# A change to a kernel

A Trainium2 kernel in Tile. Each change is traced through the code before it is run; then its result is given, and at the end why.

## The inputs

From the reference program:

~~~python
D_MODEL = 2048
BATCH = 1
SEQ = 256
DEPTH = 1
HEAD_DIM = 128
N_HEADS = D_MODEL // HEAD_DIM
N_HEADS_FOX = N_HEADS // 2
N_HEADS_DIL = N_HEADS - N_HEADS_FOX
D_FOX = N_HEADS_FOX * HEAD_DIM
D_DIL = N_HEADS_DIL * HEAD_DIM
D_MIX = D_FOX + D_DIL
SPLIT_SIZES = (D_FOX, D_FOX, D_FOX, N_HEADS_FOX, D_DIL, D_DIL, D_DIL)
SPLIT_POINTS = tuple(int(s) for s in np.cumsum(SPLIT_SIZES)[:-1])
N_IN = int(sum(SPLIT_SIZES))
D_FF = 4 * D_MODEL
Q_BLOCK = 128
DIL_PATTERNS = ((128, 1), (512, 4), (2048, 16))
DIL_BLOCK = 128
REL_BUCKETS = 32
REL_MAX_DISTANCE = 2048
NORM_EPS = 1e-6
NEG_INF = -1e30
kernel_name = "hymba_fox_dilated_hybrid"
_drawn_inputs = setup_inputs
def setup_inputs(seed: int = 0) -> dict:
    key = jax.random.key(seed)
    ks = jax.random.split(key, 12)
    f32 = jnp.float32
    return {
        "x": jax.random.normal(ks[0], (BATCH, SEQ, D_MODEL), f32),
        "norm1_g": 1.0 + 0.02 * jax.random.normal(ks[1], (DEPTH, D_MODEL), f32),
        "w_in": jax.random.normal(ks[2], (DEPTH, D_MODEL, N_IN), f32) * D_MODEL ** -0.5,
        "forget_b": jax.random.uniform(ks[3], (DEPTH, N_HEADS_FOX), f32, 1.0, 4.0),
        "rel_bias": 0.5 * jax.random.normal(ks[4], (REL_BUCKETS, N_HEADS_DIL), f32),
        "outnorm_a_g": 1.0 + 0.02 * jax.random.normal(ks[5], (DEPTH, D_FOX), f32),
        "outnorm_b_g": 1.0 + 0.02 * jax.random.normal(ks[6], (DEPTH, D_DIL), f32),
        "w_out": jax.random.normal(ks[7], (DEPTH, D_MIX, D_MODEL), f32) * D_MIX ** -0.5,
        "norm2_g": 1.0 + 0.02 * jax.random.normal(ks[8], (DEPTH, D_MODEL), f32),
        "w_mlp_in": jax.random.normal(ks[9], (DEPTH, D_MODEL, D_FF), f32) * D_MODEL ** -0.5,
        "w_mlp_out": jax.random.normal(ks[10], (DEPTH, D_FF, D_MODEL), f32) * D_FF ** -0.5,
        "final_norm_g": 1.0 + 0.02 * jax.random.normal(ks[11], (D_MODEL,), f32),
    }
def setup_inputs(seed=0):
    import zlib
    import numpy as np
    out = dict(_drawn_inputs(seed))
    spreads = {}
    factors = {'outnorm_a_g': 5.104, 'outnorm_b_g': 5.101, 'norm2_g': 3.784, 'final_norm_g': 2.908}
    for name, (base, spread) in spreads.items():
        noise = np.random.default_rng([zlib.crc32(name.encode()), seed]).standard_normal(out[name].shape)
        drawn = base * np.exp(spread * noise) if base else spread * noise
        out[name] = __import__('jax').numpy.asarray(drawn.astype(out[name].dtype))
    for name, factor in factors.items():
        out[name] = (out[name] * factor).astype(out[name].dtype)
    return out
~~~

## The kernel

This version passes the check below.

~~~python
import math
from contextlib import ExitStack
import numpy as np
import concourse.bass as bass
import concourse.tile as tile
from concourse import mybir
from concourse._compat import with_exitstack
from concourse.masks import make_identity
F32 = mybir.dt.float32
F32R = mybir.dt.float32r
BF16 = mybir.dt.bfloat16
AF = mybir.ActivationFunctionType
ALU = mybir.AluOpType
PSUM = bass.MemoryType.PSUM
DRAM = bass.MemoryType.DRAM
P = 128
D_MODEL = 2048
SEQ = 256
TB = SEQ // P
HD = 128
NH = 8
D_GRP = NH * HD
D_FF = 4 * D_MODEL
KT = D_MODEL // P
CW = 512
EPS = 1e-6
NEG = -1e30
BIG = 3e38
N_BUCKETS = 32
REL_MAX = 2048
PATTERNS = ((128, 1), (512, 4), (2048, 16))
RW = 3 * P
QSCALE = HD ** -0.5
LEAD = 3
LINE, NEAR, FAR = 64, 8, 56
TURNED = "qku"
WARM, WARM2 = 8, 1
def _constants():
    i = np.arange(P)
    upto = (i[:, None] <= i[None, :]).astype(np.float32)
    after = (i[:, None] > i[None, :]).astype(np.float32)
    tri = np.where(i[None, :] <= i[:, None], 0.0, NEG).astype(np.float32)
    head = (i[:, None] % 32 == np.arange(NH)[None, :]).astype(np.float32)
    pack = np.concatenate([after, -upto, np.zeros((P, P), np.float32), tri, head], axis=1)
    dist = np.arange(RW) - 127
    d = np.maximum(dist, 0)
    exact = N_BUCKETS // 2
    df = np.maximum(d.astype(np.float32), np.float32(1.0))
    large = exact + (
        np.log(df / np.float32(exact)) / np.float32(math.log(REL_MAX / exact)) * np.float32(N_BUCKETS - exact)
    ).astype(np.int32)
    bucket = np.where(d < exact, d, np.minimum(large, N_BUCKETS - 1))
    count = np.zeros(RW, np.int64)
    for window, dil in PATTERNS:
        count += (dist >= 0) & (dist % dil == 0) & (dist <= window)
    pick = np.zeros((N_BUCKETS + 1, RW), np.float32)
    pick[bucket, np.arange(RW)] = 1.0
    pick[N_BUCKETS] = np.where(count > 0, np.log(np.maximum(count, 1)), NEG)
    return np.ascontiguousarray(pack), pick
@with_exitstack
def kernel_body(
    ctx: ExitStack,
    tc: tile.TileContext,
    x: bass.AP,
    norm1_g: bass.AP,
    w_in: bass.AP,
    forget_b: bass.AP,
    rel_bias: bass.AP,
    outnorm_a_g: bass.AP,
    outnorm_b_g: bass.AP,
    w_out: bass.AP,
    norm2_g: bass.AP,
    w_mlp_in: bass.AP,
    w_mlp_out: bass.AP,
    final_norm_g: bass.AP,
    pack: bass.AP,
    pick: bass.AP,
    out: bass.AP,
):
    nc = tc.nc
    x2d = x.rearrange("b (t p) d -> p (b t) d", p=P)
    o2d = out.rearrange("b (t p) d -> p (b t) d", p=P)
    w_in, w_out, w_up, w_down = w_in[0], w_out[0], w_mlp_in[0], w_mlp_out[0]
    lead_in = ctx.enter_context(tc.tile_pool(name="lead_in", bufs=1))
    one = ctx.enter_context(tc.tile_pool(name="one", bufs=1))
    two = ctx.enter_context(tc.tile_pool(name="two", bufs=2))
    wraw = ctx.enter_context(tc.tile_pool(name="wraw", bufs=4))
    wsplit = ctx.enter_context(tc.tile_pool(name="wsplit", bufs=LEAD + 1))
    wide = ctx.enter_context(tc.tile_pool(name="wide", bufs=1))
    few = ctx.enter_context(tc.tile_pool(name="few", bufs=1))
    psum = ctx.enter_context(tc.tile_pool(name="psum", bufs=2, space=PSUM))
    dram = ctx.enter_context(tc.tile_pool(name="dram", bufs=1, space=DRAM))
    ctx.enter_context(tc.manual_schedule())
    chunks = []
    HALF = D_GRP // 2
    q_a, k_a, v_a = 0, D_GRP, 2 * D_GRP
    q_b, k_b, v_b = (3 * D_GRP + NH + i * D_GRP for i in range(3))
    groups = [(v_a, q_a, k_a, 1, 0), (v_a, q_a, k_a, 0, 0), (v_b, q_b, k_b, 0, 1), (v_b, q_b, k_b, 1, 1)]
    for g, (vc, qc, kc, half, kind) in enumerate(groups):
        for what, c0 in (("q", qc), ("v", vc), ("k", kc)):
            cols = CW + NH if (g == 0 and what == "v") else CW
            chunks.append((what, g, w_in, 0, c0 + half * HALF, cols, KT))
    for kind in range(2):
        for c in range(D_MODEL // CW):
            chunks.append(("o", (kind, c), w_out, kind * D_GRP, c * CW, CW, D_GRP // P))
    ROUNDS = D_FF // D_MODEL
    for r in range(ROUNDS):
        for c in range(4):
            chunks.append(("u", (r, c), w_up, 0, r * D_MODEL + c * CW, CW, KT))
        for c in range(4):
            chunks.append(("d", (r, c), w_down, r * D_MODEL, c * CW, CW, KT))
    steps, last_slot = [], {}
    for ci, (what, key, w, r0, c0, cols, kts) in enumerate(chunks):
        for s in range(kts // 2):
            steps.append((ci, s))
        last_slot[what, key] = 2 * len(steps) - 1
    raws, splits, forget_w = {}, {}, {}
    def load(i):
        if i >= len(steps) or steps[i][1] % 2 or (steps[i][0], steps[i][1] // 2) in raws:
            return
        ci, s = steps[i]
        _, _, w, r0, c0, cols, _ = chunks[ci]
        t = wraw.tile([P, 4, CW + NH], F32, name="raw")
        src = w[r0 + s * 256:r0 + s * 256 + 512, c0:c0 + cols].rearrange("(k p) c -> p k c", p=P)
        raws[ci, s // 2] = t
        if i == 0:
            return t, src
        n = 2 if i == 2 else 4
        for k in range(0, 4, n):
            nc.sync.dma_start(t[:, k:k + n, :cols], src[:, k:k + n])
    def split(i, j0=0, n=2):
        if i >= len(steps):
            return
        if j0:
            return split_rows(i, j0, n)
        ci, s = steps[i]
        t = raws[ci, s // 2][:, 2 * (s % 2):2 * (s % 2) + 2, :]
        if ci == len(chunks) - 1 and s < 4:
            hi, lo = (a[:, 4 * s:4 * s + 4, :].rearrange("p (k j) s -> p k (j s)", k=2) for a in (aT_hi, aT_lo))
        else:
            b = FAR if chunks[ci][0] in TURNED else NEAR
            hi, lo = (
                wsplit.tile([P, 2 * CW + LINE], F32R, name=n)[:, b:b + 2 * CW].rearrange("p (j c) -> p j c", j=2)
                for n in ("whi", "wlo")
            )
        if chunks[ci][5] > CW:
            f = wsplit.tile([P, 2, 2 * NH], F32R, name="wf")
            fh, fl = f[:, :, :NH], f[:, :, NH:]
            nc.gpsimd.tensor_copy(fh, t[:, :, CW:])
            nc.gpsimd.tensor_tensor(fl, t[:, :, CW:], fh.bitcast(F32), op=ALU.subtract)
            forget_w[i] = f
        splits[i] = (hi, lo)
        split_rows(i, j0, n)
    def split_rows(i, j, n):
        ci, s = steps[i]
        hi, lo = (a[:, j:j + n, :] for a in splits[i])
        t = raws[ci, s // 2][:, 2 * (s % 2) + j:2 * (s % 2) + j + n, :CW]
        nc.scalar.activation(hi, t, AF.Copy)
        nc.vector.tensor_tensor(lo, t, hi.bitcast(F32), op=ALU.subtract)
    xs = one.tile([P, TB, D_MODEL], F32, name="xs")
    grow = one.tile([48, P], F32, name="grow")
    ident = one.tile([P, P], F32, name="ident")
    zeros = two.tile([P, CW], F32, name="nat")
    warm = zeros[:, :CW // 2].bitcast(BF16)
    half_t = few.tile([P, TB], F32, name="half_t")
    ones = few.tile([P, 1], F32, name="ones")
    nc.vector.memset(zeros[:, :CW // 2], 0.0)
    nc.vector.memset(half_t, -0.5)
    nc.vector.memset(ones, 1.0)
    make_identity(nc, ident)
    def load_x(c0, c1):
        nc.sync.dma_start(xs[:, :, c0 * P:c1 * P], x2d[:, :, c0 * P:c1 * P])
    raw0, src0 = load(0)
    nc.sync.dma_start(raw0[:, 0, :CW], src0[:, 0, :])
    load_x(0, 2)
    nc.sync.dma_start(grow[0:16], norm1_g[0].rearrange("(k p) -> k p", p=P))
    nc.sync.dma_start(raw0[:, 1, :CW], src0[:, 1, :])
    load_x(2, 4)
    nc.sync.dma_start(raw0[:, 2:4, :CW], src0[:, 2:4, :])
    for c in range(1, 4):
        load_x(4 * c, 4 * c + 4)
        load(2 * c)
    fb = few.tile([P, NH], F32, name="fb")
    relx = few.tile([N_BUCKETS + 1, NH], F32, name="relx")
    nc.vector.memset(relx, 1.0)
    pk = few.tile([P, 4 * P + NH], F32, name="pk")
    pick_sb = two.tile([P, RW], F32, name="pr")[:N_BUCKETS + 1]
    def small_loads():
        for g, r0, r1 in ((norm2_g, 16, 32), (outnorm_a_g, 32, 40), (outnorm_b_g, 40, 48)):
            nc.sync.dma_start(grow[r0:r1], g[0].rearrange("(k p) -> k p", p=P))
        nc.sync.dma_start(fb, bass.AP(tensor=forget_b.tensor, offset=forget_b.offset, ap=[[0, P], [1, NH]]))
        nc.sync.dma_start(relx[:N_BUCKETS], rel_bias)
        nc.sync.dma_start(pk, pack)
        nc.sync.dma_start(pick_sb, pick)
    mask = pk[:, 2 * P:4 * P]
    head = pk[:, 4 * P:]
    gcat = one.tile([P, TB, P], F32R, name="gcat")
    pw = psum.tile([P, 512], F32, name="sc")
    def idle_products(n):
        for _ in range(n):
            nc.tensor.matmul(pw, warm[:, :P], warm, start=True, stop=True)
    nc.scalar.activation(ones, ones, AF.Copy)
    gT = lead_in.tile([P, 96], F32, name="gT")[:, :48]
    def gains(k0, k1):
        p = psum.tile([P, 512], F32, name="tr")
        nc.tensor.transpose(p[:, :k1], grow[:k1], ident[:k1, :k1])
        nc.vector.tensor_copy(gT[:, k0:k1], p[:, k0:k1])
    wide.tile([P, NEAR], F32, name="ahead")
    aT_hi = wide.tile([P, KT, SEQ], F32R, name="aT_hi")
    aT_lo = wide.tile([P, KT, SEQ], F32R, name="aT_lo")
    def split_psum(hi, lo, src, scale=None):
        if scale is None:
            nc.scalar.activation(hi, src, AF.Copy)
            nc.vector.tensor_tensor(lo, src, hi.bitcast(F32), op=ALU.subtract)
        else:
            nc.scalar.activation(hi, src, AF.Copy, scale=scale)
            nc.vector.scalar_tensor_tensor(
                lo, src, scale, hi.bitcast(F32), op0=ALU.mult, op1=ALU.subtract
            )
    def to_features(kt0, gain, n=2):
        p = psum.tile([P, 512], F32, name="tr")
        for j in range(n):
            for t in range(TB):
                c = (kt0 + j) * P
                nc.tensor.transpose(p[:, j * SEQ + t * P:j * SEQ + (t + 1) * P], xs[:, t, c:c + P], ident)
        for j in range(n):
            kt = kt0 + j
            split_psum(aT_hi[:, kt, :], aT_lo[:, kt, :], p[:, j * SEQ:(j + 1) * SEQ], gT[:, gain + kt:gain + kt + 1])
    def rsqrt(dst, ssq, n):
        w = dst.shape[1]
        v = few.tile([P, TB], F32, name="rs_v", bufs=2)[:, :w]
        t = few.tile([P, TB], F32, name="rs_t", bufs=2)[:, :w]
        nc.vector.tensor_scalar(v, ssq, 1.0 / n, EPS, op0=ALU.mult, op1=ALU.add)
        nc.gpsimd.tensor_tensor(dst, v, half_t[:, :w], op=ALU.pow)
        nc.vector.tensor_tensor(t, dst, dst, op=ALU.mult)
        nc.vector.tensor_tensor(t, t, v, op=ALU.mult)
        nc.vector.tensor_scalar(t, t, -0.5, 1.5, op0=ALU.mult, op1=ALU.add)
        nc.vector.tensor_tensor(dst, dst, t, op=ALU.mult)
    ssq1 = few.tile([P, TB, 4], F32, name="ssq1")
    ssq1s = few.tile([P, TB], F32, name="ssq1s")
    rstd1 = few.tile([P, TB], F32, name="rstd1")
    def first_squares(t, c):
        unused = yT_hi[:, 2 * (4 * t + c):2 * (4 * t + c) + 2, :].rearrange("p k s -> p (k s)")
        xc = xs[:, t, c * CW:(c + 1) * CW]
        if t == 0:
            nc.scalar.activation(unused, xc, AF.Square, accum_out=ssq1[:, t, c:c + 1])
        else:
            nc.vector.tensor_tensor_reduce(unused, xc, xc, 1.0, 0.0, ALU.mult, ALU.add, ssq1[:, t, c:c + 1])
    def first_norm():
        nc.vector.tensor_reduce(ssq1s, ssq1, axis=mybir.AxisListType.X, op=ALU.add)
        rsqrt(rstd1, ssq1s, D_MODEL)
    accs = {}
    def operands(what, key):
        if what == "o":
            return yT_hi, yT_lo, key[0] * NH
        if what == "d":
            return hT_hi, hT_lo, 0
        return aT_hi, aT_lo, 0
    def product(acc, a, kt, t, w, j, cols, go, end):
        (ah, al, base), (hi, lo) = a, w
        xh, xl = (p[:, base + kt, t * P:(t + 1) * P] for p in (ah, al))
        nc.tensor.matmul(acc, xh, hi[:, j, cols], start=go, stop=False)
        nc.tensor.matmul(acc, xl, hi[:, j, cols], start=False, stop=False)
        nc.tensor.matmul(acc, xh, lo[:, j, cols], start=False, stop=end)
    def turned_product(ci, i, j, kt, kts):
        if kt == 0:
            accs[ci] = [psum.tile([P, CW], F32, name="acc", bufs=4) for _ in range(2)]
        hi, lo = splits[i]
        terms = ((hi, aT_hi), (hi, aT_lo), (lo, aT_hi))
        for b in range(4):
            acc = accs[ci][b // 2][:, b % 2 * SEQ:(b % 2 + 1) * SEQ]
            for n, (w, a) in enumerate(terms):
                nc.tensor.matmul(acc, w[:, j, b * P:(b + 1) * P], a[:, kt, :],
                                 start=kt == 0 and b % 2 == 0 and n == 0, stop=kt == kts - 1 and n == 2,
                                 skip_group_check=True)
    def products(i, j):
        ci, s = steps[i]
        what, key, _, _, _, cols, kts = chunks[ci]
        kt = 2 * s + j
        if what in TURNED:
            return turned_product(ci, i, j, kt, kts)
        if kt == 0:
            accs[ci] = [psum.tile([P, CW], F32, name="acc", bufs=4) for _ in range(TB)]
            if cols > CW:
                accs["f"] = psum.tile([P, 512], F32, name="sc")
        a = operands(what, key)
        go, end = kt == 0, kt == kts - 1
        for t in range(TB):
            product(accs[ci][t], a, kt, t, splits[i], j, slice(0, CW), go, end)
        if cols > CW:
            for n, part in enumerate(a[:2]):
                nc.tensor.matmul(accs["f"][:2 * NH, :SEQ], forget_w[i][:, j], part[:, kt, :],
                                 start=go and n == 0, stop=end and n == 1)
    side = {}
    def at(i, f, *a):
        side.setdefault(i, []).append((f, a))
    logf = few.tile([P, TB, NH], F32, name="logf")
    lf_hi, lf_lo = (
        two.tile([P, 3 * P], F32R, name=n)[:, :2 * P].rearrange("p (t q h) -> p t q h", t=TB, q=4)
        for n in ("p_hi", "p_lo")
    )
    nc.gpsimd.memset(lf_hi.bitcast(F32), 0.0)
    nc.gpsimd.memset(lf_lo.bitcast(F32), 0.0)
    fTs = []
    def drain_f():
        fTs.append(two.tile([P, CW], F32, name="nat")[:2 * NH, :SEQ])
        nc.vector.tensor_copy(fTs[0], accs.pop("f")[:2 * NH, :SEQ])
    def forget_gates():
        f = psum.tile([P, 512], F32, name="tr")
        for t in range(TB):
            nc.tensor.transpose(f[:, 2 * t * NH:2 * (t + 1) * NH], fTs[0][:, t * P:(t + 1) * P], ident[:2 * NH, :2 * NH])
        z = few.tile([P, TB, NH], F32, name="fz")
        e = few.tile([P, TB, NH], F32, name="fe")
        u = few.tile([P, TB, NH], F32, name="fu")
        d = few.tile([P, TB, NH], F32, name="fd")
        n = few.tile([P, TB, NH], F32, name="fn")
        for t in range(TB):
            for k, add in enumerate((fb, z[:, t, :])):
                nc.vector.scalar_tensor_tensor(
                    z[:, t, :], f[:, (2 * t + k) * NH:(2 * t + k + 1) * NH], rstd1[:, t:t + 1], add,
                    op0=ALU.mult, op1=ALU.add,
                )
        nc.scalar.activation(e, z, AF.Abs)
        nc.scalar.activation(e, e, AF.Exp, scale=-1.0)
        nc.vector.tensor_scalar(u, e, 1.0, None, op0=ALU.add)
        nc.vector.tensor_scalar(d, u, 1.0, None, op0=ALU.subtract)
        nc.vector.tensor_scalar(n, d, 0.0, None, op0=ALU.is_equal)
        nc.vector.tensor_tensor(d, d, n, op=ALU.add)
        nc.vector.reciprocal(d, d)
        nc.scalar.activation(u, u, AF.Ln)
        nc.vector.tensor_tensor(u, u, d, op=ALU.mult)
        nc.vector.tensor_tensor(u, u, n, op=ALU.add)
        nc.vector.tensor_tensor(u, u, e, op=ALU.mult)
        nc.vector.scalar_tensor_tensor(logf, z, 0.0, u, op0=ALU.min, op1=ALU.subtract)
        split_psum(lf_hi[..., :NH], lf_lo[..., :NH], logf[:, :, None, :].to_broadcast([P, TB, 4, NH]))
    gate_s = one.tile([P, SEQ], F32R, name="gate_s")
    gate_t = one.tile([P, SEQ], F32R, name="gate_t")
    def gate_sums():
        m = psum.tile([P, 512], F32, name="tr")
        for t in range(TB):
            for n, lf in enumerate((lf_hi, lf_lo)):
                nc.tensor.matmul(m[:, t * P:(t + 1) * P], lf[:, t].rearrange("p q h -> p (q h)"), gcat[:, t],
                                 start=n == 0, stop=n == 1)
        m = m[:, :SEQ]
        nc.scalar.activation(gate_t, m, AF.Copy)
        nc.vector.tensor_tensor(gate_s, m, gate_t.bitcast(F32), op=ALU.subtract)
        nc.scalar.activation(gate_t[32:64], gate_s[32:64].bitcast(F32), AF.Copy)
        nc.vector.tensor_scalar(gate_s[96:128], gate_s[96:128].bitcast(F32), -1.0, None, op0=ALU.mult)
        nc.vector.tensor_scalar(gate_s[64:96], gate_t[64:96].bitcast(F32), -1.0, None, op0=ALU.mult)
        nc.vector.memset(gate_s[:64].bitcast(F32), 1.0)
        nc.vector.memset(gate_t[64:128].bitcast(F32), 1.0)
    relT = one.tile([P, NH, SEQ], F32, name="relT")
    rel_d = dram.tile([NH, RW], F32, name="rel_d")
    def rel_row():
        p = psum.tile([P, 512], F32, name="sc")
        nc.tensor.matmul(p[:NH, :RW], relx, pick_sb, start=True, stop=True)
        row = two.tile([P, RW], F32, name="neg")[:NH]
        nc.vector.tensor_copy(row, p[:NH, :RW])
        nc.gpsimd.dma_start(rel_d, row)
    def rel_back():
        nc.gpsimd.dma_start(
            yT_lo[:, NH:, :].bitcast(F32), bass.AP(tensor=rel_d.tensor, offset=rel_d.offset, ap=[[1, P], [RW, NH], [1, SEQ]])
        )
    def rel_turn():
        back = yT_lo[:, NH:, :].bitcast(F32)
        nc.gpsimd.tensor_copy(relT, bass.AP(tensor=back.tensor, offset=back.offset + SEQ - 1,
                                            ap=[back.ap[0], back.ap[1], [-1, SEQ]]))
    qkv = {}
    yT_hi = wide.tile([P, 2 * NH, SEQ], F32R, name="big_hi")
    yT_lo = wide.tile([P, 2 * NH, SEQ], F32R, name="big_lo")
    def drain_v(g, ci):
        acc = accs.pop(ci)
        vh = one.tile([P, TB, CW], F32R, name="v_hi")
        vl = one.tile([P, TB, CW], F32R, name="v_lo")
        for t in range(TB):
            split_psum(vh[:, t, :], vl[:, t, :], acc[t], rstd1[:, t:t + 1])
        qkv[g, "v"] = (vh, vl)
    rows1 = one.tile([P, SEQ], F32, name="rows1")
    def first_norm_rows():
        d = two.tile([P, CW], F32, name="nat")
        square = d[:, SEQ:SEQ + P]
        nc.gpsimd.memset(square, 1.0)
        p = psum.tile([P, 512], F32, name="tr")
        for t in range(TB):
            nc.vector.tensor_scalar(d[:, t * P:(t + 1) * P], ident, rstd1[:, t:t + 1], None, op0=ALU.mult)
        nc.tensor.matmul(p[:, :SEQ], square, d[:, :SEQ], start=True, stop=True)
        nc.scalar.activation(rows1, p[:, :SEQ], AF.Copy)
    def drain_qk(g, what, ci, half):
        if half == 0:
            qkv[g, what] = [one.tile([P, 4, SEQ], F32R, name=what + n) for n in ("_hi", "_lo")]
        th, tl = qkv[g, what]
        acc = accs[ci][half]
        n = two.tile([P, CW], F32, name="nat")
        nc.vector.scalar_tensor_tensor(
            n.rearrange("p (h s) -> p h s", h=2), acc.rearrange("p (h s) -> p h s", h=2),
            QSCALE if what == "q" else 1.0, rows1[:, None, :].to_broadcast([P, 2, SEQ]),
            op0=ALU.mult, op1=ALU.mult,
        )
        split_psum(
            th[:, 2 * half:2 * half + 2, :].rearrange("p h s -> p (h s)"),
            tl[:, 2 * half:2 * half + 2, :].rearrange("p h s -> p (h s)"), n,
        )
    decay = {}
    def decay_of(hd):
        decay[hd] = two.tile([P, SEQ], F32R, name="gate_h", bufs=1)
        nc.gpsimd.tensor_scalar(
            decay[hd], gate_t.bitcast(F32), head[:, hd:hd + 1], 1.0, op0=ALU.mult, op1=ALU.mult
        )
    probs, turned = {}, {}
    def scores(g, h):
        half, kind = groups[g][3:]
        hd = half * 4 + h
        qh, ql = qkv[g, "q"]
        kh, kl = qkv[g, "k"]
        s = psum.tile([P, 512], F32, name="sc")
        terms = ((qh, kh), (qh, kl), (ql, kh))
        spans = ((0, 0, P), (1, P, 3 * P))
        for t, c0, c1 in spans:
            if kind == 0:
                nc.tensor.matmul(s[:, c0:c1], gate_s[:, t * P:(t + 1) * P], decay[hd][:, :c1 - c0],
                                 start=True, stop=False)
            for n, (q, k) in enumerate(terms):
                nc.tensor.matmul(
                    s[:, c0:c1], q[:, h, t * P:(t + 1) * P], k[:, h, :c1 - c0],
                    start=n == 0 and kind == 1, stop=n == 2,
                )
        decay.pop(hd, None)
        neg = two.tile([P, 3 * P], F32, name="neg")
        pr = two.tile([P, 3 * P], F32, name="pr")
        st = few.tile([P, 3, TB], F32, name="st", bufs=2)
        for t, c0, c1 in spans:
            add = (mask if kind == 0 else relT[:, hd])[:, SEQ - (c1 - c0):]
            nc.vector.tensor_tensor_reduce(
                neg[:, c0:c1], s[:, c0:c1], add, -1.0, BIG, ALU.add, ALU.min, st[:, 0, t:t + 1]
            )
        for t, c0, c1 in spans:
            nc.scalar.activation(
                pr[:, c0:c1], neg[:, c0:c1], AF.Exp, bias=st[:, 0, t:t + 1], scale=-1.0,
                accum_out=st[:, 1, t:t + 1],
            )
        nc.vector.reciprocal(st[:, 2, :], st[:, 1, :])
        for t, c0, c1 in spans:
            nc.vector.tensor_scalar(pr[:, c0:c1], pr[:, c0:c1], st[:, 2, t:t + 1], None, op0=ALU.mult)
        probs[g, h] = pr
    def turn_probs(g, h):
        pr = probs.pop((g, h))
        p = psum.tile([P, 512], F32, name="tr")
        for j in range(3):
            nc.tensor.transpose(p[:, j * P:(j + 1) * P], pr[:, j * P:(j + 1) * P], ident)
        ph = two.tile([P, 3 * P], F32R, name="p_hi")
        pl = two.tile([P, 3 * P], F32R, name="p_lo")
        split_psum(ph, pl, p[:, :3 * P])
        turned[g, h] = (ph, pl)
    sq = [one.tile([P, SEQ], F32, name=f"sq{k}") for k in range(2)]
    seen = [0, 0]
    def values(g, h):
        half, kind = groups[g][3:]
        hd = kind * NH + half * 4 + h
        vh, vl = qkv[g, "v"]
        ph, pl = turned.pop((g, h))
        y = psum.tile([P, 512], F32, name="sc")
        terms = ((vh, ph), (vh, pl), (vl, ph))
        for t, c0, c1, o0 in ((0, 0, SEQ, 0), (1, SEQ, 3 * P, P)):
            for n, (v, p) in enumerate(terms):
                nc.tensor.matmul(
                    y[:, o0:SEQ], v[:, t, h * P:(h + 1) * P], p[:, c0:c1],
                    start=t == 0 and n == 0, stop=t == 1 and n == 2,
                )
        first = seen[kind] == 0
        s = sq[kind] if first else two.tile([P, SEQ], F32, name="sqt", bufs=1)
        nc.scalar.activation(s, y[:, :SEQ], AF.Square)
        if not first:
            nc.gpsimd.tensor_tensor(sq[kind], sq[kind], s, op=ALU.add)
        split_psum(yT_hi[:, hd, :], yT_lo[:, hd, :], y[:, :SEQ], gT[:, 32 + hd:33 + hd])
        seen[kind] += 1
    rstdo = [few.tile([P, TB], F32, name=f"rstdo{k}") for k in range(2)]
    def group_norm(kind):
        p = psum.tile([P, 512], F32, name="tr")
        for t in range(TB):
            nc.tensor.matmul(p[:, t:t + 1], sq[kind][:, t * P:(t + 1) * P], ones, start=t == 0, stop=t == 1,
                             skip_group_check=True)
        rsqrt(rstdo[kind], p[:, :TB], D_GRP)
    ssq2 = few.tile([P, TB, 4], F32, name="ssq2")
    ssq2s = few.tile([P, TB], F32, name="ssq2s")
    rstd2 = few.tile([P, TB], F32, name="rstd2")
    rstd2sq = few.tile([P, TB], F32, name="rstd2sq")
    def drain_o(kind, c, ci):
        acc = accs.pop(ci)
        for t in range(TB):
            xc = xs[:, t, c * CW:(c + 1) * CW]
            nc.vector.scalar_tensor_tensor(xc, acc[t], rstdo[kind][:, t:t + 1], xc, op0=ALU.mult, op1=ALU.add)
            if kind == 1:
                unused = two.tile([P, CW], F32, name="nat")
                nc.scalar.activation(unused, xc, AF.Square, accum_out=ssq2[:, t, c:c + 1])
    def second_norm():
        nc.vector.tensor_reduce(ssq2s, ssq2, axis=mybir.AxisListType.X, op=ALU.add)
        rsqrt(rstd2, ssq2s, D_MODEL)
        nc.vector.tensor_tensor(rstd2sq, rstd2, rstd2, op=ALU.mult)
    hT_hi, hT_lo = yT_hi, yT_lo
    def drain_u(c, ci):
        acc = accs.pop(ci)
        for half in range(2):
            h = two.tile([P, CW], F32, name="nat")
            nc.scalar.activation(h, acc[half], AF.Relu)
            nc.vector.tensor_tensor(h, h, h, op=ALU.mult)
            k0 = 4 * c + 2 * half
            split_psum(
                hT_hi[:, k0:k0 + 2, :].rearrange("p k s -> p (k s)"),
                hT_lo[:, k0:k0 + 2, :].rearrange("p k s -> p (k s)"), h,
            )
    gf = relT.rearrange("p h s -> p (h s)")
    ssq3 = few.tile([P, TB, 5], F32, name="ssq3")
    ssq3s = few.tile([P, TB], F32, name="ssq3s")
    rstd3 = few.tile([P, TB], F32, name="rstd3")
    def load_gf():
        nc.sync.dma_start(
            gf, bass.AP(tensor=final_norm_g.tensor, offset=final_norm_g.offset, ap=[[0, P], [1, D_MODEL]])
        )
    def drain_d(r, c, ci):
        for t in range(TB):
            add_down(accs[ci][t], t, slice(c * CW, (c + 1) * CW), c if r == ROUNDS - 1 else None)
    def add_down(acc, t, cs, n):
        nc.vector.scalar_tensor_tensor(
            xs[:, t, cs], acc[:, :cs.stop - cs.start], rstd2sq[:, t:t + 1], xs[:, t, cs], op0=ALU.mult, op1=ALU.add
        )
        if n is not None:
            unused = two.tile([P, CW], F32, name="nat")
            unused, xc, total = unused[:, :cs.stop - cs.start], xs[:, t, cs], ssq3[:, t, n:n + 1]
            if cs.stop < D_MODEL:
                nc.scalar.activation(unused, xc, AF.Square, accum_out=total)
                put_gain(t, cs)
            else:
                nc.vector.tensor_tensor_reduce(unused, xc, xc, 1.0, 0.0, ALU.mult, ALU.add, total)
    def put_gain(t, cs):
        nc.vector.tensor_tensor(xs[:, t, cs], xs[:, t, cs], gf[:, cs], op=ALU.mult)
    def sum_before(t, n):
        s = ssq3s[:, t:t + 1]
        nc.vector.tensor_reduce(s, ssq3[:, t, :n], axis=mybir.AxisListType.X, op=ALU.add)
        nc.vector.tensor_scalar(s, s, D_MODEL * EPS, None, op0=ALU.add)
    def finish(t, n, cs):
        r, s = rstd3[:, t:t + 1], ssq3s[:, t:t + 1]
        v = few.tile([P, 1], F32, name="fi_v", bufs=2)
        u = few.tile([P, 1], F32, name="fi_u", bufs=2)
        ru = few.tile([P, 1], F32, name="fi_ru", bufs=2)
        nc.vector.tensor_scalar(v, ssq3[:, t, n:n + 1], s, 1.0 / D_MODEL, op0=ALU.add, op1=ALU.mult)
        nc.gpsimd.tensor_tensor(r, v, half_t[:, :1], op=ALU.pow)
        put_gain(t, cs)
        nc.vector.scalar_tensor_tensor(u, r, v, r, op0=ALU.mult, op1=ALU.mult)
        nc.vector.tensor_scalar(u, u, -0.5, 1.5, op0=ALU.mult, op1=ALU.add)
        nc.gpsimd.tensor_tensor(ru, r, u, op=ALU.mult)
        for c, (a, b) in enumerate(((0, 384), (384, 896), (896, 1408), (1408, 2048))):
            xc = xs[:, t, a:b]
            if c == 1:
                nc.scalar.activation(xc, xc, AF.Copy, scale=ru)
            else:
                nc.vector.tensor_scalar(xc, xc, r, u, op0=ALU.mult, op1=ALU.mult)
            nc.sync.dma_start(o2d[:, t, a:b], xc)
    def last_chunk(done):
        ci = len(chunks) - 1
        what, key, _, _, _, _, kts = chunks[ci]
        i0 = len(steps) - kts // 2
        c0 = D_MODEL - CW
        for t, a, b, n in ((0, 0, CW, 3), (1, 0, CW // 2, 3), (1, CW // 2, CW, 4)):
            acc = psum.tile([P, CW], F32, name="acc", bufs=4)
            for kt in range(kts):
                if t == 0 and kt % 2 == 0:
                    split(done + 1 + kt // 2)
                product(acc[:, :b - a], operands(what, key), kt, t, splits[i0 + kt // 2], kt % 2, slice(a, b),
                        kt == 0, kt == kts - 1)
                if t == 0:
                    run_side(2 * i0 + kt)
            if b == CW:
                sum_before(t, n)
            add_down(acc, t, slice(c0 + a, c0 + b), n)
            if b == CW:
                finish(t, n, slice(c0 + a, c0 + b))
    def run_side(n):
        for f, a in side.get(n, []):
            f(*a)
    for ci, (what, key, *_rest) in enumerate(chunks[:-1]):
        e = last_slot[what, key]
        if what == "v":
            at(e, drain_v, key, ci)
            if key == 0:
                at(e, drain_f)
                at(e + 2, forget_gates)
                at(e + 6, gate_sums)
                at(e + 4, rel_row)
                at(e + 5, rel_back)
                at(e + 55, rel_turn)
        elif what in "qk":
            late = 14 if what == "q" else 0
            at(e + late, drain_qk, key, what, ci, 0)
            at(e + late + 1, drain_qk, key, what, ci, 1)
            if what == "k":
                kind = groups[key][4]
                for h in range(4):
                    n = e + 6 + 4 * h
                    if kind == 0:
                        at(n - 3, decay_of, groups[key][3] * 4 + h)
                    at(n, scores, key, h)
                    at(n + 6, turn_probs, key, h)
                    at(n + 11, values, key, h)
                    if h == 3 and key % 2:
                        at(n + 13, group_norm, kind)
        elif what == "o":
            at(e, drain_o, *key, ci)
            if key[0] == 1:
                at(e + 2, to_features, 4 * key[1], 16)
                at(e + 3, to_features, 4 * key[1] + 2, 16)
                if key[1] == 3:
                    at(e + 4, second_norm)
        elif what == "u":
            at(e, drain_u, key[1], ci)
        else:
            at(e, drain_d, *key, ci)
            if key == (ROUNDS - 1, 0):
                at(e - 8, load_gf)
    idle_products(WARM)
    split(0, 0, 1)
    gains(0, 16)
    to_features(0, 0, 1)
    split(0, 1, 1)
    to_features(1, 0, 1)
    idle_products(WARM2)
    at(0, split, 1)
    at(0, to_features, 2, 0, 1)
    at(0, to_features, 3, 0, 1)
    for k in range(4, KT):
        at(k - 3, to_features, k, 0, 1)
    for i, n in enumerate((1, 3, 4, 6, 8, 10, 12, 13, 15)):
        at(n, split, i + 2)
    for c in range(4):
        for t in range(TB):
            at(3 * c + 4 + t, first_squares, t, c)
    at(9, small_loads)
    at(15, first_norm)
    at(19, first_norm_rows)
    at(20, gains, 16, 48)
    at(21, nc.vector.tensor_copy, gcat, pk[:, :2 * P].rearrange("p (t s) -> p t s", t=TB))
    ahead = 2 * LEAD + 1
    final = len(steps) - KT // 2
    upto = {final - 4: final, final - 3: final + 1, final - 2: final + 3, final - 1: final + 5}
    done = 10
    for i in range(final):
        if i:
            load(i + ahead)
        for k in range(done + 1, upto.get(i, i + LEAD) + 1):
            split(k)
            load(k + LEAD + 2)
            done = k
        for j in range(2):
            products(i, j)
            run_side(2 * i + j)
    last_chunk(done)
_INS = ['x', 'norm1_g', 'w_in', 'forget_b', 'rel_bias', 'outnorm_a_g', 'outnorm_b_g', 'w_out', 'norm2_g',
        'w_mlp_in', 'w_mlp_out', 'final_norm_g']
_OUTS = [((1, 256, 2048), 'float32')]
def kernel(**inputs):
    import numpy as _np
    import concourse.bacc as _bacc
    import concourse.tile as _tile
    from concourse import mybir as _mybir
    from concourse.bass_utils import run_bass_kernel_spmd as _run
    nc = _bacc.Bacc("TRN2", target_bir_lowering=False, num_devices=1)
    arrays, args = {}, []
    consts = dict(zip(("pack", "pick"), _constants()))
    for name in _INS + list(consts):
        a = _np.ascontiguousarray(consts[name] if name in consts else inputs[name])
        arrays[f"in_{name}_dram"] = a
        args.append(nc.dram_tensor(f"in_{name}_dram", a.shape, _mybir.dt.from_np(a.dtype), kind="ExternalInput").ap())
    for i, (shape, dtype) in enumerate(_OUTS):
        dt = _mybir.dt.from_np(_np.dtype(dtype))
        args.append(nc.dram_tensor(f"out_{i}_dram", shape, dt, kind="ExternalOutput").ap())
    with _tile.TileContext(nc) as tc:
        kernel_body(tc, *args)
    r = _run(nc, [arrays], core_ids=[0])
    got = tuple(r.results[0][f"out_{i}_dram"] for i in range(len(_OUTS)))
    return got[0]
~~~

## The check

Each version is built for the chip and then run in the instruction-level simulator with its race detector on. The run must end, and the outputs must be finite and agree with the reference within bounds. A version can fail by a data race, a semaphore race, a deadlock, NaN or inf, wrong values, a read of memory that it has not written, or a refusal by the build. The simulator fills memory that was never written with NaN and refuses most reads of bytes that still belong to an earlier tile. Tile gives a tile its slot at its first write; tiles of one tag take their slots in the order in which the code first writes them, while other ready work may be reordered; a deadlock over slots is found when the kernel is built. The race detector takes semaphore waits and drains, with what follows from them, as order. Queue order serves between TensorE's matmuls and transposes, except in the row-tile case below; on another engine it does not order a compute instruction's write after an earlier compute instruction's read, whatever the distance. It also counts as data races, when nothing orders them, two engines on one PSUM bank and 32-partition quadrant, reads included; two matmuls from different row tiles of one tiling mode into one bank and quadrant; and two Pool instructions in which different Q7 cores both read or both write the same 16 partitions, the cores being counted from each operand's start partition. A wait on an engine's compute instruction covers its earlier compute instructions. Most reads of SBUF or PSUM bytes last written under another tensor's name are refused, padding included.

## Change 1, to the kernel above

~~~diff
--- before.py
+++ after.py
@@ -41,7 +41,7 @@
     after = (i[:, None] > i[None, :]).astype(np.float32)
     tri = np.where(i[None, :] <= i[:, None], 0.0, NEG).astype(np.float32)
     head = (i[:, None] % 32 == np.arange(NH)[None, :]).astype(np.float32)
-    pack = np.concatenate([after, -upto, np.zeros((P, P), np.float32), tri, head], axis=1)
+    pack = np.concatenate([np.zeros((P, P), np.float32), tri, head, after, -upto], axis=1)
     dist = np.arange(RW) - 127
     d = np.maximum(dist, 0)
     exact = N_BUCKETS // 2
@@ -183,17 +183,19 @@
     fb = few.tile([P, NH], F32, name="fb")
     relx = few.tile([N_BUCKETS + 1, NH], F32, name="relx")
     nc.vector.memset(relx, 1.0)
-    pk = few.tile([P, 4 * P + NH], F32, name="pk")
+    pk = few.tile([P, 2 * P + NH], F32, name="pk")
+    sums = two.tile([P, CW], F32, name="nat")[:, :2 * P]
     pick_sb = two.tile([P, RW], F32, name="pr")[:N_BUCKETS + 1]
     def small_loads():
         for g, r0, r1 in ((norm2_g, 16, 32), (outnorm_a_g, 32, 40), (outnorm_b_g, 40, 48)):
             nc.sync.dma_start(grow[r0:r1], g[0].rearrange("(k p) -> k p", p=P))
         nc.sync.dma_start(fb, bass.AP(tensor=forget_b.tensor, offset=forget_b.offset, ap=[[0, P], [1, NH]]))
         nc.sync.dma_start(relx[:N_BUCKETS], rel_bias)
-        nc.sync.dma_start(pk, pack)
+        nc.sync.dma_start(pk, pack[:, :2 * P + NH])
+        nc.sync.dma_start(sums, pack[:, 2 * P + NH:])
         nc.sync.dma_start(pick_sb, pick)
-    mask = pk[:, 2 * P:4 * P]
-    head = pk[:, 4 * P:]
+    mask = pk[:, :2 * P]
+    head = pk[:, 2 * P:]
     gcat = one.tile([P, TB, P], F32R, name="gcat")
     pw = psum.tile([P, 512], F32, name="sc")
     def idle_products(n):
@@ -291,6 +293,9 @@
             for n, part in enumerate(a[:2]):
                 nc.tensor.matmul(accs["f"][:2 * NH, :SEQ], forget_w[i][:, j], part[:, kt, :],
                                  start=go and n == 0, stop=end and n == 1)
+    def settle():
+        p = psum.tile([P, 512], F32, name="tr")
+        nc.tensor.transpose(p[:, :P], ident, ident)
     side = {}
     def at(i, f, *a):
         side.setdefault(i, []).append((f, a))
@@ -402,7 +407,7 @@
         )
     decay = {}
     def decay_of(hd):
-        decay[hd] = two.tile([P, SEQ], F32R, name="gate_h", bufs=1)
+        decay[hd] = two.tile([P, SEQ], F32R, name="gate_h")
         nc.gpsimd.tensor_scalar(
             decay[hd], gate_t.bitcast(F32), head[:, hd:hd + 1], 1.0, op0=ALU.mult, op1=ALU.mult
         )
@@ -581,6 +586,7 @@
         e = last_slot[what, key]
         if what == "v":
             at(e, drain_v, key, ci)
+            at(e, settle)
             if key == 0:
                 at(e, drain_f)
                 at(e + 2, forget_gates)
@@ -589,20 +595,23 @@
                 at(e + 5, rel_back)
                 at(e + 55, rel_turn)
         elif what in "qk":
-            late = 14 if what == "q" else 0
-            at(e + late, drain_qk, key, what, ci, 0)
-            at(e + late + 1, drain_qk, key, what, ci, 1)
+            for half in range(2):
+                at(e + (2 + 5 * half if what == "q" else half), drain_qk, key, what, ci, half)
             if what == "k":
                 kind = groups[key][4]
-                for h in range(4):
-                    n = e + 6 + 4 * h
-                    if kind == 0:
-                        at(n - 3, decay_of, groups[key][3] * 4 + h)
-                    at(n, scores, key, h)
-                    at(n + 6, turn_probs, key, h)
-                    at(n + 11, values, key, h)
-                    if h == 3 and key % 2:
-                        at(n + 13, group_norm, kind)
+                for pair in range(2):
+                    n = e + 6 + 7 * pair
+                    for h in (2 * pair, 2 * pair + 1):
+                        if kind == 0:
+                            at(n - 3, decay_of, groups[key][3] * 4 + h)
+                        at(n, scores, key, h)
+                        at(n + 14, values, key, h)
+                    for h in (2 * pair, 2 * pair + 1):
+                        at(n + 7, turn_probs, key, h)
+                    if pair == 0 and key < 3:
+                        at(n, settle)
+                if key % 2:
+                    at(e + 29, group_norm, kind)
         elif what == "o":
             at(e, drain_o, *key, ci)
             if key[0] == 1:
@@ -614,6 +623,8 @@
             at(e, drain_u, key[1], ci)
         else:
             at(e, drain_d, *key, ci)
+            if key[1] == 3:
+                at(e, settle)
             if key == (ROUNDS - 1, 0):
                 at(e - 8, load_gf)
     idle_products(WARM)
@@ -637,7 +648,7 @@
     at(15, first_norm)
     at(19, first_norm_rows)
     at(20, gains, 16, 48)
-    at(21, nc.vector.tensor_copy, gcat, pk[:, :2 * P].rearrange("p (t s) -> p t s", t=TB))
+    at(18, nc.vector.tensor_copy, gcat, sums.rearrange("p (t s) -> p t s", t=TB))
     ahead = 2 * LEAD + 1
     final = len(steps) - KT // 2
     upto = {final - 4: final, final - 3: final + 1, final - 2: final + 3, final - 1: final + 5}
~~~

### Trace

1. The hunks, in order.
 - `_constants`: the columns of `pack` become zeros, tri, head, after, -upto. Total width stays 4P+8 = 520.
 - `pk` shrinks to 2P+NH = 264 columns. `sums` is a new tile of tag "nat" in `two` (2 slots), with 256 of its 512 columns used. `small_loads` gets two DMAs in place of one. `mask` and `head` are re-indexed.
 - `settle` is new: a tile of PSUM tag "tr" and one transpose of `ident`.
 - `gate_h` loses `bufs=1` and so has 2 slots.
 - `at(e, settle)` is added for v chunks.
 - q drains move from e+14, e+15 to e+2, e+7. k drains stay at e, e+1.
 - Scores, turns and values are grouped in pairs. `group_norm` goes to e+29.
 - `settle` is added after the "d" chunks with c = 3.
 - The `gcat` copy moves from slot 21 to 18 and reads `sums`.

2. Does the new layout still give each reader its columns? `pack[:, :264]` holds zeros 0..127, tri 128..255 and head 256..263. `mask = pk[:, :2 * P]` is zeros|tri, as before, and `head = pk[:, 2 * P:]` is the 8 head columns. `pack[:, 264:]` is after|-upto, 256 columns, which equals the width of `sums`. Shapes and contents agree.

3. Who writes `sums` before the slot-18 copy? `at(9, small_loads)` writes it by DMA and slot 18 reads it later in code order, so Tile makes the wait. The copy into `gcat` is fp32 to F32R on Vector, as before. The first reader of `gcat` is `gate_sums` at 31+6 = 37.

4. Tag "nat" has 2 slots. First writes in code order: `zeros` at the start, `sums` at slot 9, then the q0 drain's `n`, then `d` of `first_norm_rows`, and so on. `zeros` is last read by `idle_products(WARM2)`, before slot 0 of the main loop, so its slot is free for the third tile. `sums` has its last reader at slot 18. `d`, first written at slot 19, takes a slot of the tag whose last reader has finished. No cycle arises there. This does depend on where the q0 drain falls, so its slot is worked out next.

5. Slot numbers by hand. Chunk 0 is ("q", 0) with `kts` = 16. `for s in range(kts // 2)` adds 8 steps, so `last_slot["q", 0]` = 2*8-1 = 15. The v0 chunk ends at 31, k0 at 47, q1 at 63. For q0 the new line `at(e + (2 + 5 * half if what == "q" else half), drain_qk, ...)` gives half 0 at 17 and half 1 at 22. The old slots were 29 and 30.

6. What does `drain_qk(0, "q", 0, 0)` read at slot 17? Its accumulator `accs[0][0]` is complete at slot 15. Its second tensor input is `rows1[:, None, :].to_broadcast([P, 2, SEQ])`. Who writes `rows1`? The only writer is `nc.scalar.activation(rows1, p[:, :SEQ], AF.Copy)` inside `first_norm_rows`. It is registered by `at(19, first_norm_rows)`, which the diff leaves alone. `rows1` is made by `one.tile(...)` with no memset.

7. Could the call order rescue it? Slots run through `run_side(2 * i + j)`. Slot 17 is i = 8, j = 1 and slot 19 is i = 9, j = 1. The drain is therefore traced two slots ahead of the writer. A dependency is built from earlier accesses, and `rows1` has none at that point, so no wait on slot 19 can arise. The later Scalar write would instead be held behind this read. The drain reads `rows1` with nothing ever written under that name. Half 1 at slot 22 is after slot 19 and sound. For groups 1 to 3 `rows1` has long been written. Only the very first half drain is affected, and on every schedule.

8. Could one blame `rstd1` as well? `first_norm` runs at 15, ahead of `first_norm_rows` at 19. Every `ssq1` column is written by 3*3+4+1 = 14. That chain is in order, so the gap is only `rows1`.

9. The remaining changes, for an earlier failure. Tag "acc" has 4 slots: q0 holds 2 until 22, v0 takes the other 2 at slot 16, and k0 needs 2 at slot 32. That fits. For q1, drains fall at 65 and 70, while v1 takes the two slots freed by k0's drains at 47 and 48.

10. Pairs, with e = 47: decays for pair 0 at 50, scores at 53, turns at 60, values at 67; pair 1 decays at 57, scores at 60, turns at 67, values at 74. At slot 60 the list holds pair 0's turns first, since that loop body registers them first, so both "pr" slots are read before pair 1's scores want them. At slot 67 pair 0's values are registered ahead of pair 1's turns, so "p_hi" and "p_lo" are free in turn. Two decay tiles are alive together and `gate_h` now has 2 slots. `drain_qk` of q1 rewrites "q_hi" at 65, after the last scores of group 0 at 60. `drain_v` of v1 comes at 79, after the values at 74.

11. `settle` writes a "tr" tile that has no reader. `ident` is fp32 in SBUF and the output is fp32 in PSUM, within one bank, which is legal. Its tile is freed after its single access.

12. Space: `pk` drops 256*4 = 1024 bytes, and the extra `gate_h` slot adds 256*4 = 1024 bytes. `sums` uses a slot that exists already. The sum is neutral.

13. Weighing. The slots, tags, shapes and pairing hold. The one certain fault is the q0 half-0 drain at slot 17 reading `rows1`, first written at slot 19. The simulator's memory there is NaN, so NaN would follow if the read were let through. The read itself is met first. The builder might instead reject a tile read before it has a slot, but the printed lines do not show that. The forecast is a failure by a read of memory never written.

Verdict before the run: it reads memory that it has not written, or goes out of bounds (chance of passing: 3 in 100).

### Result

The version read memory that it had not written, or went out of bounds.

~~~text
RuntimeError: Attempt to read data for sbuf tensor rows1_140 (id: 36) accessed memory that's uninitialized
~~~

## Trying a fix

Steps 6 and 7 found it: `rows1_140` is `rows1`, read by the first `drain_qk` at slot 17, before `first_norm_rows` at 19. With `first_norm_rows` left at 19, the drain must follow it.

~~~diff
--- before.py
+++ after.py
@@ -597,5 +597,5 @@
         elif what in "qk":
             for half in range(2):
-                at(e + (2 + 5 * half if what == "q" else half), drain_qk, key, what, ci, half)
+                at(e + (5 + 2 * half if what == "q" else half), drain_qk, key, what, ci, half)
             if what == "k":
                 kind = groups[key][4]
~~~

The q0 halves now drain at 20 and 22, both after `rows1` is written at 19 and `sums` is last read at 18, so "nat" rotates freely. For q1 they fall at 68 and 70, after the scores at 60; k1 takes "acc" slots only at 80. No space is added. What remains is a fault in the pairing or `settle` that the first failure hid, which the recount of slots does not show. Chance of passing: 88 in 100.

The patched version passed the check.

The run confirms the cure in the simulator, not on a chip: `first_norm_rows` at 19 now precedes the first drain at 20, and the paired loops and every `settle` stay. It gives up some earliness: the 5 in `5 + 2 * half` moves half 0 three slots later in all four groups, though groups 1 to 3 needed no move, and the halves sit two slots apart instead of five. Mending by an earlier `first_norm_rows` was not run.

## Why change 1 failed

The rule comes from the code and the run: a tile must be written, in traced order, before a compute instruction such as this Vector one reads it, because Tile makes its own waits only on accesses already traced.

The kernel before change 1 had `late = 14`, so the q0 drains ran at 29 and 30, after slot 19. The reordered score, turn and value loops have no part in this fault.

A chip would be harmed too: q heads 0 and 1 of group 0 would be scaled by whatever SBUF held (not run).

The trace in hindsight. Steps 5 to 7 decided it, and their numbers 15, 17, 22, 29, 30 and 19 hold when recounted. The result settles the doubt in step 13: the build let the early read through and the simulator refused it. The failing version's build, which refuses a deadlock over slots, ended, so it bears out the slot claims of steps 9 and 10 that far and found room for the tiles of step 12; its simulator run stopped too early to test the rest. The patched version keeps the `sums`, `pk` and `gate_h` lines and the loops for the pairs, so its run does take the call order that step 10 traced at slots 60 and 67. Its q1 drains fall at 68 and 70, not at the 65 of steps 9 and 10. Step 1 is too wide on one point: the loop runs over `chunks[:-1]`, so the last "d" chunk, (3, 3), gets no `settle`; it also leaves out the `settle` at `n` for pair 0 of groups 0 to 2. Neither touches the fault.

To carry over. When a hand-placed call is moved earlier, or one that it reads from is moved later, compute the absolute slots for every group and compare them with the first write of everything that the call reads; calls in one slot run in the order in which they were registered. A one-time producer such as `first_norm_rows` can come too late for the first group alone.
